# A change to a kernel

A Trainium2 kernel in raw Bass. Each change is traced through the code before it is run; then its result is given, and at the end why.

## The inputs

From the reference program:

~~~python
D_MODEL = 1024
BATCH = 1
SEQ = 512
DEPTH = 2
PLE_DIM = 256
HEAD_DIM = 64
CHUNK = 128
A_HEADS = 4
A_WIDTH = A_HEADS * HEAD_DIM
B_HEADS = 6
B_WIDTH = B_HEADS * HEAD_DIM
RET_THETA = 10000.0
C_HEADS = 6
C_KV_HEADS = 2
C_GROUP = C_HEADS // C_KV_HEADS
C_WIDTH = C_HEADS * HEAD_DIM
C_KV_WIDTH = C_KV_HEADS * HEAD_DIM
WINDOW = 128
ROPE_THETA = 500000.0
ROPE_DIM = HEAD_DIM // 4
MIX_WIDTH = A_WIDTH + B_WIDTH + C_WIDTH
IN_SIZES = (A_WIDTH, A_WIDTH, B_WIDTH, B_WIDTH, B_WIDTH, B_WIDTH, C_WIDTH, C_KV_WIDTH, C_KV_WIDTH)
IN_WIDTH = 2 * A_WIDTH + 4 * B_WIDTH + C_WIDTH + 2 * C_KV_WIDTH
D_FF = ((8 * D_MODEL + 3 * 256 - 1) // (3 * 256)) * 256
EPS = 1e-6
NEG_INF = -1e30
kernel_name = 'hymba_style_gmlp_retention_swa_hybrid'
_drawn_inputs = setup_inputs
def setup_inputs(seed: int = 0) -> dict:
    key = jax.random.key(seed)
    ks = jax.random.split(key, 19)
    f32 = jnp.float32
    def nrm(k, shape, scale):
        return jax.random.normal(k, shape, f32) * scale
    def gain(k, shape):
        return 1.0 + 0.1 * jax.random.normal(k, shape, f32)
    return {
        'x': nrm(ks[0], (BATCH, SEQ, D_MODEL), 1.0),
        'p': nrm(ks[1], (DEPTH, BATCH, SEQ, PLE_DIM), 1.0),
        'norm_mix_pre': gain(ks[2], (DEPTH, D_MODEL)),
        'w_in': nrm(ks[3], (DEPTH, D_MODEL, IN_WIDTH), D_MODEL ** -0.5),
        'gmlp_ln_w': gain(ks[4], (DEPTH, A_WIDTH)),
        'gmlp_ln_b': nrm(ks[5], (DEPTH, A_WIDTH), 0.02),
        'gmlp_ws': nrm(ks[6], (DEPTH, A_HEADS, CHUNK, CHUNK), CHUNK ** -0.5),
        'gmlp_bs': 1.0 + nrm(ks[7], (DEPTH, A_HEADS, CHUNK), 0.1),
        'ret_gn_w': gain(ks[8], (DEPTH, B_WIDTH)),
        'attn_sinks': nrm(ks[9], (DEPTH, C_HEADS), 0.5),
        'w_out': nrm(ks[10], (DEPTH, MIX_WIDTH, D_MODEL), MIX_WIDTH ** -0.5),
        'norm_mix_post': gain(ks[11], (DEPTH, D_MODEL)),
        'norm_ffn_pre': gain(ks[12], (DEPTH, D_MODEL)),
        'w_ffn_in': nrm(ks[13], (DEPTH, D_MODEL, 2 * D_FF), D_MODEL ** -0.5),
        'w_ffn_out': nrm(ks[14], (DEPTH, D_FF, D_MODEL), D_FF ** -0.5),
        'norm_ffn_post': gain(ks[15], (DEPTH, D_MODEL)),
        'w_ple_gate': nrm(ks[16], (DEPTH, D_MODEL, D_MODEL), D_MODEL ** -0.5),
        'w_ple_proj': nrm(ks[17], (DEPTH, PLE_DIM, D_MODEL), PLE_DIM ** -0.5),
        'ple_norm': gain(ks[18], (DEPTH, D_MODEL)),
    }
def setup_inputs(seed=0):
    import zlib
    import numpy as np
    out = dict(_drawn_inputs(seed))
    spreads = {}
    factors = {'gmlp_ln_b': 6.022, 'attn_sinks': 3.251}
    for name, (base, spread) in spreads.items():
        noise = np.random.default_rng([zlib.crc32(name.encode()), seed]).standard_normal(out[name].shape)
        drawn = base * np.exp(spread * noise) if base else spread * noise
        out[name] = jnp.asarray(drawn.astype(out[name].dtype))
    for name, factor in factors.items():
        out[name] = (out[name] * factor).astype(out[name].dtype)
    return out
~~~

## The kernel

This version passes the check below. Parts that the changes do not touch are left out, as marked.

~~~python
import numpy as np
import concourse.bass as bass
from concourse import mybir
F32 = mybir.dt.float32
F32R = mybir.dt.float32r
BF16 = mybir.dt.bfloat16
I32 = mybir.dt.int32
ALU = mybir.AluOpType
ACT = mybir.ActivationFunctionType
AX = mybir.AxisListType
P = 128
D = 1024
S = 512
TILES = S // P
KD = D // P
HD = 64
A_HEADS = 4
B_HEADS = 6
C_HEADS = 6
BW = B_HEADS * HD
AW = A_HEADS * HD
FF = 2816
FCH = FF // P
PLE = 256
EPS = 1e-6
NEG = -1e30
SLOTS = 3
RAWS = 3
PIECE = 1024
GROUPS = {
# ... lines 31 to 38 left out
GNAMES = list(GROUPS)
def plan_strips():
    strips = []
    for g, (_, width) in GROUPS.items():
        n = 1 if width == 256 else 2
        strips += [("in", g, i) for i in range(n)]
    strips += [("out", None, i) for i in (3, 2, 1, 0)]
    strips += [("ffn", None, j) for j in range(FCH)]
    strips += [("fo", None, i) for i in range(FCH // 2)]
    strips += [("ple", None, 0)]
    strips += [("gate", None, i) for i in range(4)]
    return strips
STRIPS = plan_strips()
NS = len(STRIPS)
SIDX = {s: i for i, s in enumerate(STRIPS)}
def plan_mixers():
    at = {}
    def put(u, *e):
        at.setdefault(u, []).append(e)
# ... lines 58 to 60 left out
        for step, name in ((0, "swa_cur"), (1, "swa_prev"), (4, "swa_PT"), (6, "swa_o"), (9, "swa_yT")):
            put(u + step, name, c)
        u = 34 + 4 * c
        for step, name in ((0, "ret_T"), (2, "ret_sc"), (3, "ret_o")):
# ... lines 65 to 71 left out
def plan_schedule(depth):
# ... lines 73 to 76 left out
    layer = 0
    def add(*e, lay=None):
        ev.append((layer if lay is None else lay, e))
    def mm(strip, m, lay=None):
        add("mm", strip, m, lay=lay)
    def close(strip):
        add("conv", SIDX[strip] + SLOTS)
    def tail(pair, renew, after):
# ... lines 85 to 102 left out
    for layer in range(depth):
# ... lines 104 to 202 left out
ACT_EVAC = ["ckv", "cq", "bv", "a", "bg"]
DVE_EVAC = ["bk", "bq"]
POSTS = ["mix", "ffn", "ple"]
TSTAGES = ["mix", "ffn", "gate"]
# ... lines 207 to 209 left out
    def angles(half, theta):
        inv = (1.0 / (f(theta) ** (np.arange(half, dtype=f) / f(half)))).astype(f)
        a = (pos[:, None] * inv[None, :]).astype(f).reshape(TILES, P, half).transpose(1, 0, 2)
        return np.cos(a).astype(f).reshape(P, -1), np.sin(a).astype(f).reshape(P, -1)
# ... lines 214 to 225 left out
TABLE_COLS = {}
# ... lines 227 to 231 left out
TABLE_W = _at
def build_trunk(nc, depth, x_in, p_t, pre_mix, w_in, ln_w, ln_b, ws_t, bs_t, gn_w, sinks, w_out,
                post_mix, pre_ffn, w_ffn_in, w_ffn_out, post_ffn, w_gate, w_ple, ple_norm,
                table, later, out):
    KB = 1024
    BASE = (nc.sbuf_base + 31) // 32 * 32
    def place(name, shape, dt, kb):
        return nc.alloc_sbuf_tensor_at(name, shape, dt, offset=BASE + int(kb * KB))
# ... lines 240 to 260 left out
    bv = place("bv", [P, TILES, BW], F32, 86)
# ... lines 262 to 294 left out
    def T_(name):
        a, b = TABLE_COLS[name]
        return tab[:, a:b]
    tiny_at = [0]
    def small(n):
        a = tiny_at[0]
        tiny_at[0] += n
        return tiny[:, a:a + n]
# ... lines 303 to 322 left out
    rvt = small(6)
    s_v, s_o, v_shift, v_sum = ([decay[:, m, i, :] for m in range(TILES)] for i in range(4))
    gmu = small(4)
    gvar = small(4)
    gvt = small(4)
    gr = [small(4) for _ in range(2)]
    banks = [nc.alloc_psum_tensor(f"bank{i}", [P, 512], F32) for i in range(8)]
    sems = {}
    def sem(name):
        sems[name] = nc.alloc_semaphore(name)
        return sems[name]
# ... lines 334 to 338 left out
    params_loaded = sem("params_loaded")
    ws_loaded = sem("ws_loaded")
    post_w_loaded = sem("post_w_loaded")
    pre_w_loaded = sem("pre_w_loaded")
    mix_col_loaded = sem("mix_col_loaded")
    ple_w_loaded = sem("ple_w_loaded")
    p_loaded = sem("p_loaded")
    stored = sem("stored")
    hi_ready = sem("hi_ready")
    lo_ready = sem("lo_ready")
    mm_done = sem("mm_done")
    x_T = sem("x_T")
    h_hi_ready = sem("h_hi_ready")
    h_lo_ready = sem("h_lo_ready")
    post_sq = sem("post_sq")
    post_r = sem("post_r")
    x_new = sem("x_new")
    ple_ready = sem("ple_ready")
    pre_sq = sem("pre_sq")
    pre_r = sem("pre_r")
    xn_ready = sem("xn_ready")
    evac_act = sem("evac_act")
    evac_dve = sem("evac_dve")
    ck_roped = sem("ck_roped")
    cq_roped = sem("cq_roped")
    b_roped = sem("b_roped")
    v_summed = sem("v_summed")
    v_shifted = sem("v_shifted")
    state_zero = sem("state_zero")
    swa_T = sem("swa_T")
    swa_cT = sem("swa_cT")
    swa_cur = sem("swa_cur")
    swa_S = sem("swa_S")
    swa_prev = sem("swa_prev")
    swa_m = sem("swa_m")
    swa_exp = sem("swa_exp")
    swa_PT = sem("swa_PT")
    swa_PTm = sem("swa_PTm")
    swa_o = sem("swa_o")
    swa_yr = sem("swa_yr")
    ret_T = sem("ret_T")
    ret_kqT = sem("ret_kqT")
    ret_sc = sem("ret_sc")
    ret_scm = sem("ret_scm")
    ret_o = sem("ret_o")
    ret_kv = sem("ret_kv")
    ret_state = sem("ret_state")
    ret_oread = sem("ret_oread")
    ret_v = sem("ret_v")
    ret_r = sem("ret_r")
    ret_yr = sem("ret_yr")
    y_T = sem("y_T")
    y_hi_ready = sem("y_hi_ready")
    y_lo_ready = sem("y_lo_ready")
    ws_ready = sem("ws_ready")
# ... lines 394 to 409 left out
    order_mm = {(layer, *e[1:]): i for i, (layer, e) in enumerate(
        [entry for entry in schedule if entry[1][0] == "mm"])}
    last_use = {layer * NS + SIDX[strip]: i for (layer, strip, _), i in order_mm.items()}
    order_yT = []
    for layer, e in schedule:
        if e[0] in ("swa_yT", "ret_yT", "gmlp_yT"):
            order_yT += [(layer, e)] * (2 if e[0] == "gmlp_yT" else 1)
    def y_count(layer, e):
        return len(order_yT) - order_yT[::-1].index((layer, e))
    order_T = [(layer, *e[1:]) for layer, e in schedule if e[0] == "T"]
    def t_count(layer, stage, m, half=1):
        return 2 * order_T.index((layer, stage, m)) + half + 1
    order_post = [(layer, *e[1:]) for layer, e in schedule if e[0] == "post"]
    def post_count(layer, stage, m):
        return order_post.index((layer, stage, m)) + 1
    def post_used(n):
        layer, stage, m = order_post[n - 1]
        if stage == "ple":
            return ple_ready, layer * TILES + m + 1
        return x_new, x_count(layer, stage, m)
    def x_count(layer, stage, m):
        return layer * 3 * TILES + TSTAGES.index(stage) * TILES + m + 1
    def pre_count(layer, stage, m):
        return layer * 2 * TILES + (TILES if stage == "ffn" else 0) + m + 1
    def xn_count(layer, m):
        return layer * TILES + m + 1
    def mm_count(layer, strip, m):
        return order_mm[(layer, strip, m)] + 1
    def used_count(g):
        return last_use[g] + 1
    def group_final(gname):
        n = 1 if GROUPS[gname][1] == 256 else 2
        return ("in", gname, n - 1)
    def evac(layer, gname, m):
        if gname in ACT_EVAC:
            return evac_act, layer * 4 * len(ACT_EVAC) + 4 * ACT_EVAC.index(gname) + m + 1
        return evac_dve, layer * 4 * len(DVE_EVAC) + 4 * DVE_EVAC.index(gname) + m + 1
    def pieces(g):
        layer, (kind, name, i) = g // NS, STRIPS[g % NS]
        def view(w, k0, kn, c0, cn):
            return w[layer, k0 * P:(k0 + kn) * P, c0:c0 + cn].rearrange("(k p) c -> p k c", p=P)
        if kind == "in":
            c0, width = GROUPS[name]
            kn = KD // (1 if width == 256 else 2)
            return [view(w_in, i * kn + j * kn // 2, kn // 2, c0, width) for j in range(2)]
        if kind == "ffn":
            return [view(w_ffn_in, 0, KD, j * FF + i * P, P) for j in range(2)]
        w = {"out": w_out, "fo": w_ffn_out, "gate": w_gate, "ple": w_ple}[kind]
        return [view(w, 2 * i + j, 1, 0, D) for j in range(2)]
    def piece_size(g):
        kind, name, _ = STRIPS[g % NS]
        return GROUPS[name][1] * (4 if GROUPS[name][1] == 256 else 2) if kind == "in" else PIECE
    def in_parts(g, j):
        kind, name, i = STRIPS[g % NS]
        n = piece_size(g)
        if kind == "out" and 2 <= 2 * i + j < 5:
            return [(slice(0, n), gn_col[:, 2 * i + j - 2:2 * i + j - 1])]
        if kind != "in":
            return [(slice(0, n), None)]
        width = GROUPS[name][1]
        kn = n // width
        k0 = (i * 2 + j) * kn
        return [(slice(k * width, (k + 1) * width), mix_col[:, k0 + k:k0 + k + 1]) for k in range(kn)]
    def swa_bank(c, g):
        return banks[4 + 2 * (c % 2) + g]
    def ret_y_bank(c):
        return banks[7] if c < TILES - 1 else banks[5]
    with nc.Block() as block:
        @block.sync
        def _(sp):
            def load_x(m):
                sp.dma_start(x[:, m, :], x_in[m * P:(m + 1) * P, :]).then_inc(x_loaded[m], 16)
# ... lines 482 to 484 left out
            for g in range(depth * NS):
                layer, s = divmod(g, NS)
                if s == 3:
                    if layer:
                        sp.wait_ge(mm_done, used_count((layer - 1) * NS + SIDX[("gate", None, 0)]))
                        sp.wait_ge(x_new, x_count(layer - 1, "ffn", 3))
                    sp.dma_start(wsT[:], ws_t[layer]).then_inc(ws_loaded, 16)
# ... lines 492 to 503 left out
                if s == SIDX[("ple", None, 0)]:
                    sp.wait_ge(mm_done, used_count(layer * NS + SIDX[("fo", None, 5)]))
                    sp.dma_start(ple_w[:], ple_norm[layer:layer + 1, :].partition_broadcast(P)).then_inc(ple_w_loaded, 16)
                    if layer + 1 < depth:
# ... lines 508 to 517 left out
                        load_x(1)
                    if q == 2:
                        load_x(2)
                        sp.dma_start(tab[:, P:TABLE_W], table[:, P:TABLE_W]).then_inc(table_loaded, 16)
                        load_x(3)
                        sp.dma_start(later_m[:], later).then_inc(consts_loaded, 16)
            for m in range(TILES):
                sp.wait_ge(x_new, x_count(depth - 1, "gate", m))
                sp.dma_start(out[m * P:(m + 1) * P, :], x[:, m, :]).then_inc(stored, 16)
            sp.wait_ge(stored, 16 * TILES)
        @block.tensor
        def _(pe):
            def mm3(out_ap, a_hi, a_lo, b_hi, b_lo, start, stop):
                pe.matmul(out_ap, a_hi, b_hi, start=start, stop=False, skip_group_check=True)
                pe.matmul(out_ap, a_hi, b_lo, start=False, stop=False, skip_group_check=True)
                return pe.matmul(out_ap, a_lo, b_hi, start=False, stop=stop, skip_group_check=True)
            def ts(m):
                return slice(m * P, (m + 1) * P)
            def mm_in(layer, g, strip, m):
                _, name, i = strip
                width = GROUPS[name][1]
                n = 1 if width == 256 else 2
                kn = KD // n
                if i == 0:
                    gi = GNAMES.index(name)
                    if gi:
                        pe.wait_ge(*evac(layer, GNAMES[gi - 1], m))
                    else:
                        pe.wait_ge(h_lo_ready, t_count(layer, "mix", m))
                hi = w_hi[g % SLOTS][:, 0:kn * width].rearrange("p (k c) -> p k c", k=kn)
                lo = w_lo[g % SLOTS][:, 0:kn * width].rearrange("p (k c) -> p k c", k=kn)
                for k in range(kn):
                    if k % (kn // 2) == 0:
                        pe.wait_ge(lo_ready, 2 * g + 1 + k // (kn // 2))
                    kk = i * kn + k
                    last = mm3(banks[m][:, 0:width], h_hi[:, kk, ts(m)], h_lo[:, kk, ts(m)],
                               hi[:, k, :], lo[:, k, :], kk == 0, kk == KD - 1)
                return last
            def mm_rows(a_hi, a_lo, k0, g, m, first, final):
                for k in range(2):
                    for half in range(2):
                        c = slice(k * D + half * 512, k * D + half * 512 + 512)
                        last = mm3(banks[2 * m + half][:, :], a_hi[:, k0 + k, ts(m)], a_lo[:, k0 + k, ts(m)],
                                   w_hi[g % SLOTS][:, c], w_lo[g % SLOTS][:, c],
                                   first and k == 0, final and k == 1)
                return last
            def mm_ffn(layer, g, strip, m):
                j = strip[2]
                cols = slice(0, S) if m is None else slice(m * S // 2, (m + 1) * S // 2)
                for part in range(2):
                    for k in range(KD):
                        c = slice(part * PIECE + k * P, part * PIECE + (k + 1) * P)
                        last = mm3(banks[2 * (j % 4) + part][:, cols], w_hi[g % SLOTS][:, c],
                                   w_lo[g % SLOTS][:, c], h_hi[:, k, cols], h_lo[:, k, cols],
                                   k == 0, k == KD - 1)
                return last
            def block_of(layer, strip, m):
                g = layer * NS + SIDX[strip]
                kind, _, i = strip
                if kind != "in":
                    pe.wait_ge(lo_ready, 2 * (g + 1))
                if kind == "in":
                    last = mm_in(layer, g, strip, m)
                elif kind == "out":
                    if i == 3:
                        if m < 2:
                            pe.wait_ge(*evac(layer, GNAMES[-1], 2 * m + 1))
                        if m == 2:
                            pe.wait_ge(y_lo_ready, y_count(layer, ("ret_yT", 3)))
# ... lines 587 to 591 left out
                elif kind == "ffn":
                    if m is not None:
                        pe.wait_ge(h_lo_ready, t_count(layer, "ffn", max(2 * m + 1, i)))
                    else:
                        if i >= 4:
                            pe.wait_ge(mid_lo_ready, layer * FCH + i - 3)
                        else:
                            pe.wait_ge(h_lo_ready, t_count(layer, "ffn", 3))
                    last = mm_ffn(layer, g, strip, m)
                elif kind == "fo":
                    if i == 0:
# ... lines 603 to 610 left out
                else:
                    if i == 0:
                        pe.wait_ge(ple_ready, layer * TILES + m + 1)
                    last = mm_rows(h_hi, h_lo, 2 * i, g, m, i == 0, i == 3)
                last.then_inc(mm_done, 1)
            def transposes(layer, stage, m):
                src = x[:, m, :]
# ... lines 618 to 633 left out
            def rows(g):
                return slice(HD * g, HD * (g + 1))
            pe.wait_ge(ident_loaded, 16)
            for layer, e in schedule:
# ... lines 638 to 670 left out
                elif kind == "swa_PT":
                    c = e[1]
                    pe.wait_ge(swa_exp, layer * TILES + c + 1)
                    for hh in range(C_HEADS):
                        last = pe.transpose(swa_bank(c, hh // 3)[:, (hh % 3) * P:(hh % 3 + 1) * P],
                                            prob[c % 2][:, hh, :], T_("ident"))
                    last.then_inc(swa_PT, 1)
                elif kind == "swa_o":
                    c = e[1]
                    pe.wait_ge(swa_PTm, layer * TILES + c + 1)
                    for hh in range(C_HEADS):
                        o = swa_bank(c, 0)[:, hh * HD:(hh + 1) * HD]
                        g = hh // 3
                        last = pe.matmul(o, ptl[c % 2][:, hh, :], cv[:, c, rows(g)], start=True, stop=(c == 0),
                                         skip_group_check=True)
                        if c:
                            last = pe.matmul(o, ptu[c % 2][:, hh, :], cv[:, c - 1, rows(g)], start=False,
                                             stop=True, skip_group_check=True)
                    last.then_inc(swa_o, 1)
# ... lines 690 to 695 left out
                                            T_("ident"))
                    last.then_inc(y_T, 1)
                elif kind == "ret_T":
                    c = e[1]
                    pe.wait_ge(b_roped, layer * 2 * TILES + TILES + c + 1)
                    if c:
                        pe.wait_ge(ret_oread, layer * TILES + c)
                        pe.wait_ge(ret_state, layer * 3 + c)
                    else:
                        pe.wait_ge(y_lo_ready, y_count(layer, ("swa_yT", 2)))
                    for i, src in enumerate((bk, bq)):
                        for j in range(3):
                            last = pe.transpose(banks[4 + i][:, j * P:(j + 1) * P],
                                                src[:, c, j * P:(j + 1) * P], T_("ident"))
                    last.then_inc(ret_T, 1)
                elif kind == "ret_sc":
                    c = e[1]
                    pe.wait_ge(ret_kqT, layer * TILES + c + 1)
                    for j in range(3):
                        for g in range(2):
                            last = pe.matmul(banks[4 + g][:, j * P:(j + 1) * P], kqT[rows(g), 0, j, :],
                                             kqT[rows(g), 1, j, :], start=True, stop=True,
                                             skip_group_check=True)
                    last.then_inc(ret_sc, 1)
                elif kind == "ret_o":
                    c = e[1]
                    pe.wait_ge(ret_scm, layer * TILES + c + 1)
                    if c == 0:
                        pe.wait_ge(evac_act, evac(layer, "bv", 3)[1])
                    else:
                        pe.wait_ge(ret_state, layer * 3 + c)
                    for j in range(3):
                        if c:
                            pe.matmul(banks[4][:, j * P:(j + 1) * P], kqT[:, 1, j, :], state[:, j, :],
                                      start=True, stop=False, skip_group_check=True)
                        for g in range(2):
                            cols = slice(j * P + g * HD, j * P + (g + 1) * HD)
                            last = pe.matmul(banks[4][:, cols], scm[:, g, j, :], bv[:, c, cols],
                                             start=(c == 0), stop=True, skip_group_check=True)
                    last.then_inc(ret_o, 1)
                    if c < TILES - 1:
                        for j in range(3):
                            last = pe.matmul(banks[5][:, j * P:(j + 1) * P], bk[:, c, j * P:(j + 1) * P],
                                             bv[:, c, j * P:(j + 1) * P], start=True, stop=True,
                                             skip_group_check=True)
                        last.then_inc(ret_kv, 1)
                elif kind == "ret_yT":
                    c = e[1]
                    pe.wait_ge(ret_yr, layer * TILES + c + 1)
                    if c == 0:
                        pe.wait_ge(y_lo_ready, y_count(layer, ("swa_yT", 3)))
                    elif c < TILES - 1:
                        pe.wait_ge(y_lo_ready, y_count(layer, ("ret_yT", c - 1)))
                    for k in range(3):
                        last = pe.transpose(ret_y_bank(c)[:, k * P:(k + 1) * P], ret_y[:, c, k * P:(k + 1) * P],
                                            T_("ident"))
                    last.then_inc(y_T, 1)
                elif kind == "gmlp_mix":
                    pe.wait_ge(gm_vn, layer * TILES + TILES)
                    pe.wait_ge(ws_ready, layer + 1)
                    pe.wait_ge(y_lo_ready, y_count(layer, ("ret_yT", 2)))
                    for hh in range(A_HEADS):
                        col = (hh % 2) * TILES * HD
                        last = pe.matmul(banks[6 + hh // 2][:, col:col + TILES * HD], wsT[:, hh, :],
                                         vn[:, :, hh * HD:(hh + 1) * HD], start=True, stop=True,
                                         skip_group_check=True)
                    last.then_inc(gm_mix, 1)
# ... lines 763 to 770 left out
        def _(act):
            def y_split(layer, e, bank, dst):
                n = y_count(layer, e)
                act.wait_ge(y_T, n)
                act.activation(dst, bank, ACT.Copy).then_inc(y_hi_ready, 1)
            def conv(g):
                if g >= depth * NS:
                    return
                n = piece_size(g)
                if g >= SLOTS:
                    act.wait_ge(mm_done, used_count(g - SLOTS))
                for j in range(2):
                    q = 2 * g + j
# ... lines 784 to 788 left out
                    for cols, col in in_parts(g, j):
                        last = act.activation(w_hi[g % SLOTS][:, j * n + cols.start:j * n + cols.stop],
                                              raw[q % RAWS][:, cols], ACT.Copy,
                                              scale=1.0 if col is None else col)
                    last.then_inc(hi_ready, 1)
            squares = [0, 0]
            def after_squares():
                if squares[0]:
                    act.wait_ge(pre_sq, squares[0])
                if squares[1]:
                    act.wait_ge(post_sq, squares[1])
# ... lines 800 to 813 left out
            def split_T(layer, stage, m):
                for half in range(2):
                    dst = h_hi[:, 4 * half:4 * half + 4, m * P:(m + 1) * P]
                    act.wait_ge(x_T, t_count(layer, stage, m, half))
                    src = banks[2 * m + half][:, :].rearrange("p (k t) -> p k t", k=4)
                    act.activation(dst, src, ACT.Copy).then_inc(h_hi_ready, 1)
            for layer, e in schedule:
                kind = e[0]
# ... lines 822 to 825 left out
                elif kind == "post":
                    _, stage, m = e
                    n = post_count(layer, stage, m)
                    strip = {"mix": ("out", None, 0), "ffn": ("fo", None, FCH // 2 - 1),
                             "ple": ("ple", None, 0)}[stage]
                    act.wait_ge(mm_done, mm_count(layer, strip, m))
                    if n > 2:
                        act.wait_ge(post_r, n - 2)
# ... lines 834 to 839 left out
                    if stage == "ffn" and m == 0:
                        act.wait_ge(p_loaded, 16 * (layer + 1))
                        act.activation(p_hi[:], p_raw[:], ACT.Copy).then_inc(p_hi_ready, 1)
                elif kind == "pre":
                    pre(layer, e[1], e[2])
                elif kind == "gated":
                    m = e[1]
                    act.wait_ge(mm_done, mm_count(layer, ("gate", None, 3), m))
                    if m or layer:
                        act.wait_ge(x_new, x_count(layer, "gate", m) - 1)
                    act.activation(sig[:, 0:512], banks[2 * m][:, :], ACT.Sigmoid)
                    act.activation(sig[:, 512:D], banks[2 * m + 1][:, :], ACT.Sigmoid).then_inc(sig_ready, 1)
                elif kind == "mid":
                    j = e[1]
                    act.wait_ge(mm_done, mm_count(layer, ("ffn", None, j), 1 if j < 3 else None))
                    if j or layer:
                        act.wait_ge(prod_ready, layer * FCH + j)
# ... lines 857 to 860 left out
                    act.activation(mid_hi[:, j, :], banks[2 * (j % 4) + 1][:, :],
                                   ACT.Copy).then_inc(mid_hi_ready, 1)
                elif kind == "swa_T":
                    c = e[1]
                    act.wait_ge(swa_T, layer * TILES + c + 1)
                    act.activation(cT[:, :, c * P:(c + 1) * P],
                                   banks[4][:, :].rearrange("p (k t) -> p k t", k=4),
                                   ACT.Copy).then_inc(swa_cT, 1)
                elif kind == "swa_cur":
                    c = e[1]
# ... lines 871 to 873 left out
                    for g in range(2):
                        last = act.activation(prob[c % 2][:, 3 * g:3 * g + 3, :],
                                              swa_bank(c, g)[:, 0:BW].rearrange("p (h t) -> p h t", h=3),
                                              ACT.Copy)
                    last.then_inc(swa_S, 1)
                elif kind == "swa_prev":
                    c = e[1]
                    act.wait_ge(swa_m, layer * TILES + c + 1)
                    for hh in range(C_HEADS):
                        act.activation(prob[c % 2][:, hh, :], prob[c % 2][:, hh, :], ACT.Exp, scale=HD ** -0.5,
                                       bias=negm[c % 2][:, hh:hh + 1],
                                       accum_out=lsum[c % 2][:, hh:hh + 1])
                    act.activation(esink[c % 2], dsink[c % 2], ACT.Exp).then_inc(swa_exp, 1)
                elif kind == "swa_yT":
# ... lines 888 to 890 left out
                elif kind == "ret_T":
                    c = e[1]
                    act.wait_ge(ret_T, layer * TILES + c + 1)
                    for i in range(2):
                        last = act.activation(kqT[:, i, :, :],
                                              banks[4 + i][:, 0:BW].rearrange("p (k t) -> p k t", k=3),
                                              ACT.Copy)
                    last.then_inc(ret_kqT, 1)
                elif kind == "ret_o":
                    c = e[1]
                    act.wait_ge(ret_o, layer * TILES + c + 1)
                    act.activation(ret_oc[:, c, :], banks[4][:, 0:BW], ACT.Copy)
                    if c or layer:
                        act.wait_ge(ret_v, layer * TILES + c)
                    act.activation(ret_sq[:], banks[4][:, 0:BW], ACT.Square).then_inc(ret_oread, 1)
                elif kind == "ret_yT":
                    c = e[1]
                    y_split(layer, e, ret_y_bank(c)[:, 0:BW].rearrange("p (k t) -> p k t", k=3),
                            y_hi[:, 2:5, c * P:(c + 1) * P])
                elif kind == "gmlp_yT":
                    n = y_count(layer, e)
                    for k in range(2):
                        act.wait_ge(y_T, n - 1 + k)
                        act.activation(y_hi[:, k, :], banks[6 + k][:, :], ACT.Copy).then_inc(y_hi_ready, 1)
                elif kind == "mm" and e[1][0] == "in":
                    _, strip, m = e
                    name = strip[1]
                    if strip != group_final(name) or name not in ACT_EVAC:
                        continue
                    act.wait_ge(mm_done, mm_count(layer, strip, m))
                    if name == "ckv":
                        act.wait_ge(pre_r, pre_count(layer, "mix", m))
                        act.activation(ck[:, m, :], banks[m][:, 0:P], ACT.Copy, scale=r_mix[m])
                        act.activation(cv[:, m, :], banks[m][:, P:2 * P], ACT.Copy, scale=r_mix[m]).then_inc(evac_act, 1)
                    elif name == "cq":
                        if m >= 2:
                            act.wait_ge(swa_T, layer * TILES + m - 1)
                        act.activation(cq[m % 2][:].rearrange("p (j g d) -> p g j d", j=3, g=2),
                                       banks[m][:, 0:BW].rearrange("p (g j d) -> p g j d", j=3, g=2),
                                       ACT.Copy, scale=r_mix[m]).then_inc(evac_act, 1)
                    elif name == "bv":
                        act.wait_ge(v_shifted, layer * TILES + m + 1)
                        for hh in range(B_HEADS):
                            c = slice(hh * HD, (hh + 1) * HD)
                            last = act.activation(bv[:, m, c], banks[m][:, c], ACT.Identity,
                                                  bias=v_shift[m][:, hh:hh + 1], scale=s_v[m][:, hh:hh + 1])
                        last.then_inc(evac_act, 1)
                    elif name == "bg":
                        act.activation(bg[:, m, :], banks[m][:, 0:BW], ACT.Silu, scale=r_mix[m]).then_inc(evac_act, 1)
                    else:
                        if m == 0:
                            act.wait_ge(swa_prev, (layer + 1) * 3)
                        act.activation(uv[:, m, :], banks[m][:, :], ACT.Gelu_apprx_tanh,
                                       scale=r_mix[m]).then_inc(evac_act, 1)
        @block.gpsimd
        def _(pool):
            steps = [0]
            def step(ins):
                steps[0] += 1
                ins.then_inc(pool_step, 1)
                pool.wait_ge(pool_step, steps[0])
            pool.memset(half_neg, -0.5).then_inc(pool_init, 1)
            pool.memset(neg_big, NEG).then_inc(pool_init, 1)
            pool.wait_ge(pool_init, 2)
            def pre(layer, stage, m):
                n = pre_count(layer, stage, m)
                pool.wait_ge(pre_sq, n)
                if stage == "ffn" and xn_count(layer, m) > 2:
                    pool.wait_ge(xn_ready, xn_count(layer, m) - 2)
                if n > 1:
                    pool.wait_ge(pre_r, n - 1)
                step(pool.tensor_scalar(t_pre, ss_pre[n % 2], EPS, None, ALU.add))
                last = pool.tensor_tensor(r_mix[m] if stage == "mix" else r_pre[n % 2], t_pre, half_neg[:, 0:1],
                                          ALU.pow)
                last.then_inc(pre_r, 1)
                if stage == "mix":
                    h = slice(m * B_HEADS, (m + 1) * B_HEADS)
                    pool.wait_ge(pre_r, n)
                    if n == 1:
                        pool.wait_ge(table_loaded, 16)
                    pool.tensor_scalar(s_v[m], T_("ks")[:, h], r_mix[m], r_mix[m], ALU.mult, ALU.mult)
                    step(pool.tensor_scalar(s_o[m], T_("qs")[:, h], r_mix[m], None, ALU.mult))
            for layer, e in schedule:
                kind = e[0]
                if kind == "post":
                    n = post_count(layer, e[1], e[2])
                    pool.wait_ge(post_sq, 2 * n)
                    if n > 2:
                        pool.wait_ge(*post_used(n - 2))
                    if n > 1:
                        pool.wait_ge(post_r, n - 1)
                    step(pool.tensor_scalar(t_post, ss_post[n % 2][:, 0:1], ss_post[n % 2][:, 1:2], EPS,
                                            ALU.add, ALU.add))
                    pool.tensor_tensor(r_post[n % 2], t_post, half_neg[:, 0:1], ALU.pow).then_inc(post_r, 1)
                elif kind == "pre":
                    pre(layer, e[1], e[2])
                elif kind == "swa_cur" and e[1] == 0:
                    if layer:
                        pool.wait_ge(x_new, x_count(layer - 1, "ffn", 3))
                    pool.memset(state[:], 0.0).then_inc(state_zero, 1)
                    pool.wait_ge(ws_loaded, 16 * (layer + 1))
                    pool.affine_select(out=wsT[:], in_=wsT[:], compare_op=ALU.is_ge, fill=0.0, base=0,
                                       pattern=[[0, A_HEADS], [1, P]],
                                       channel_multiplier=-1).then_inc(ws_ready, 1)
                elif kind == "mm" and e[1] == group_final("bv"):
                    m = e[2]
                    pool.wait_ge(v_summed, layer * TILES + m + 1)
                    step(pool.tensor_scalar(v_shift[m], v_sum[m], -1.0 / HD, None, ALU.mult))
                    pool.tensor_tensor(v_shift[m], v_shift[m], s_v[m], ALU.mult).then_inc(v_shifted, 1)
                elif kind == "ret_o":
                    c = e[1]
                    n = layer * TILES + c + 1
                    oc = ret_oc[:, c, :].rearrange("p (h d) -> p h d", h=6)
                    pool.wait_ge(ret_v, n)
                    if n > 1:
                        pool.wait_ge(ret_r, n - 1)
                    step(pool.tensor_tensor(rvt, rvar[c], s_o[c], ALU.mult))
                    step(pool.tensor_tensor(rvt, rvt, s_o[c], ALU.mult))
                    step(pool.tensor_scalar(rvt, rvt, 1.0 / HD, EPS, ALU.mult, ALU.add))
                    step(pool.tensor_tensor(rr, rvt, half_neg, ALU.pow))
                    step(pool.tensor_tensor(rr, rr, s_o[c], ALU.mult))
                    pool.tensor_tensor(oc, oc, rr[:, :, None].to_broadcast([P, 6, HD]), ALU.mult).then_inc(ret_r, 1)
                elif kind == "gmlp_v":
                    n = layer * TILES + e[1] + 1
                    pool.wait_ge(gm_v, n)
                    if n > 2:
                        pool.wait_ge(gm_vn, n - 2)
                    if n > 1:
                        pool.wait_ge(gm_r, n - 1)
                    step(pool.tensor_scalar(gvt, gvar, 1.0 / HD, EPS, ALU.mult, ALU.add))
                    pool.tensor_tensor(gr[e[1] % 2], gvt, half_neg[:, 0:A_HEADS], ALU.pow).then_inc(gm_r, 1)
        @block.vector
        def _(dve):
            counts = {}
            def done(ins, signal):
                counts[signal.name] = counts.get(signal.name, 0) + 1
                ins.then_inc(signal, 1)
                return signal, counts[signal.name]
            def landed(token):
                if token:
                    dve.wait_ge(*token)
            def step(ins):
                landed(done(ins, dve_step))
            def heads(ap, n):
                return ap.rearrange("p (h d) -> p h d", h=n)
            def conv(g):
# ... lines 1037 to 1039 left out
                for j in range(2):
# ... lines 1041 to 1044 left out
                    for cols, col in in_parts(g, j):
                        if col is None:
                            last = dve.tensor_tensor(lo, raw[q % RAWS][:, cols], hi, ALU.subtract)
                        else:
                            last = dve.scalar_tensor_tensor(out=lo[:, cols], in0=raw[q % RAWS][:, cols],
                                                            scalar=col, in1=hi[:, cols],
                                                            op0=ALU.mult, op1=ALU.subtract)
                    done(last, lo_ready)
            def pre(layer, m):
                n = pre_count(layer, "ffn", m)
                dve.wait_ge(pre_r, n)
                if xn_count(layer, m) > 2:
                    lay, r = divmod(xn_count(layer, m) - 3, TILES)
                    dve.wait_ge(x_T, t_count(lay, "ffn", r))
                dve.wait_ge(pre_w_loaded, 16 * (layer + 1))
                done(dve.scalar_tensor_tensor(out=xn[(xn_count(layer, m) - 1) % 2][:], in0=x[:, m, :],
                                              scalar=r_pre[n % 2], in1=pre_w[:], op0=ALU.mult, op1=ALU.mult), xn_ready)
            def rope_full(layer, which, m):
                dst = (bk, bq)[which]
                xr = banks[m][:, 0:BW].rearrange("p (h s d) -> p h s d", h=6, s=2)
                ar = rope_a[:].rearrange("p (h s d) -> p h s d", h=6, s=2)
                br = rope_b[:].rearrange("p (h s d) -> p h s d", h=6, s=2)
                cos = T_("rcos")[:, m * 32:(m + 1) * 32][:, None, None, :].to_broadcast([P, 6, 2, 32])
                sin = T_("rsin")[:, m * 32:(m + 1) * 32][:, None, None, :].to_broadcast([P, 6, 2, 32])
                landed(spent.get("rope"))
                dve.tensor_tensor(ar, xr, cos, ALU.mult)
                landed(done(dve.tensor_tensor(br, xr, sin, ALU.mult), evac_dve))
                o = dst[:, m, :].rearrange("p (h s d) -> p h s d", h=6, s=2)
                dve.tensor_tensor(o[:, :, 0, :], ar[:, :, 0, :], br[:, :, 1, :], ALU.subtract)
                spent["rope"] = done(dve.tensor_tensor(o[:, :, 1, :], ar[:, :, 1, :], br[:, :, 0, :], ALU.add), b_roped)
            def rope_part(buf, n, m, signal):
                xr = heads(buf, n)[:, :, 0:16].rearrange("p h (s d) -> p h s d", s=2)
                ar = rope_a[:, 0:16 * n].rearrange("p (h s d) -> p h s d", h=n, s=2)
                br = rope_b[:, 0:16 * n].rearrange("p (h s d) -> p h s d", h=n, s=2)
                landed(spent.get("rope"))
                cos = T_("scos")[:, m * 8:(m + 1) * 8][:, None, None, :].to_broadcast([P, n, 2, 8])
                sin = T_("ssin")[:, m * 8:(m + 1) * 8][:, None, None, :].to_broadcast([P, n, 2, 8])
                dve.tensor_tensor(ar, xr, cos, ALU.mult)
                step(dve.tensor_tensor(br, xr, sin, ALU.mult))
                dve.tensor_tensor(xr[:, :, 0, :], ar[:, :, 0, :], br[:, :, 1, :], ALU.subtract)
                spent["rope"] = done(dve.tensor_tensor(xr[:, :, 1, :], ar[:, :, 1, :], br[:, :, 0, :], ALU.add), signal)
            def y_split(layer, e, bank, hi, lo):
                dve.wait_ge(y_hi_ready, y_count(layer, e))
                done(dve.tensor_tensor(lo, bank, hi.bitcast(F32), ALU.subtract), y_lo_ready)
            def mask3(ap):
                return ap[:, None, :].to_broadcast([P, 3, P])
            dve.wait_ge(pool_init, 2)
            spent = {}
            def split_T(layer, stage, m):
                for half in range(2):
                    src = banks[2 * m + half][:, :].rearrange("p (k t) -> p k t", k=4)
                    hi = h_hi[:, 4 * half:4 * half + 4, m * P:(m + 1) * P]
                    lo = h_lo[:, 4 * half:4 * half + 4, m * P:(m + 1) * P]
                    dve.wait_ge(h_hi_ready, t_count(layer, stage, m, half))
                    done(dve.tensor_tensor(lo, src, hi.bitcast(F32), ALU.subtract), h_lo_ready)
            for layer, e in schedule:
# ... lines 1101 to 1200 left out
                elif kind == "ret_o":
                    c = e[1]
                    if c < TILES - 1:
# ... lines 1204 to 1206 left out
                        landed(spent.get("state"))
                        for r in (slice(0, HD), slice(HD, P)):
                            st = state[r, :, r]
                            kv = banks[5][:, 0:BW].rearrange("p (j e) -> p j e", j=3)[r, :, r]
                            last = dve.tensor_tensor(st, st, kv, ALU.add)
                        spent["state"] = done(last, ret_state)
                    dve.wait_ge(ret_oread, layer * TILES + c + 1)
                    done(dve.tensor_reduce(rvar[c], heads(ret_sq[:], 6), AX.X, ALU.add), ret_v)
                elif kind == "ret_norm":
                    c = e[1]
                    dve.wait_ge(evac_act, evac(layer, "bg", c)[1])
                    dve.wait_ge(ret_r, layer * TILES + c + 1)
                    done(dve.tensor_tensor(ret_y[:, c, :], ret_oc[:, c, :], bg[:, c, :], ALU.mult), ret_yr)
                elif kind == "ret_yT":
                    c = e[1]
                    y_split(layer, e, ret_y_bank(c)[:, 0:BW].rearrange("p (k t) -> p k t", k=3),
                            y_hi[:, 2:5, c * P:(c + 1) * P], y_lo[:, 2:5, c * P:(c + 1) * P])
                elif kind == "gmlp_v":
                    m = e[1]
                    dve.wait_ge(evac_act, evac(layer, "a", m)[1])
                    v = heads(uv[:, m, AW:2 * AW], A_HEADS)
                    step(dve.tensor_reduce(gmu, v, AX.X, ALU.add))
                    step(dve.tensor_scalar(gmu, gmu, 1.0 / HD, None, ALU.mult))
                    step(dve.tensor_tensor(heads(vn[:, m, :], A_HEADS), v,
                                           gmu[:, :, None].to_broadcast([P, A_HEADS, HD]), ALU.subtract))
                    step(dve.tensor_tensor(vsq[:], vn[:, m, :], vn[:, m, :], ALU.mult))
                    if m or layer:
                        dve.wait_ge(gm_r, layer * TILES + m)
                    done(dve.tensor_reduce(gvar, heads(vsq[:], A_HEADS), AX.X, ALU.add), gm_v)
                elif kind == "gmlp_n":
                    m = e[1]
                    dve.wait_ge(gm_r, layer * TILES + m + 1)
                    vch = heads(vn[:, m, :], A_HEADS)
                    step(dve.tensor_tensor(vch, vch, gr[m % 2][:, :, None].to_broadcast([P, A_HEADS, HD]),
                                           ALU.mult))
                    step(dve.tensor_tensor(vn[:, m, :], vn[:, m, :], lnw[:], ALU.mult))
                    done(dve.tensor_tensor(vn[:, m, :], vn[:, m, :], lnb[:], ALU.add), gm_vn)
                elif kind == "gmlp_mix":
                    dve.wait_ge(gm_mix, layer + 1)
                    for b in range(2):
                        mixed = banks[6 + b][:, :].rearrange("p (h c d) -> p h c d", h=2, c=TILES)
                        bias = bs[:, 2 * b:2 * b + 2, None, None].to_broadcast([P, 2, TILES, HD])
                        both = vn[:, :, 2 * b * HD:(2 * b + 2) * HD].rearrange("p c (h d) -> p h c d", h=2)
                        biased = done(dve.tensor_tensor(both, mixed, bias, ALU.add), dve_step)
                    landed(biased)
                    u = uv[:, :, 0:AW]
                    done(dve.tensor_tensor(u, u, vn[:], ALU.mult), gm_ya)
                elif kind == "gmlp_yT":
                    n = y_count(layer, e)
                    for k in range(2):
                        dve.wait_ge(y_hi_ready, n - 1 + k)
                        done(dve.tensor_tensor(y_lo[:, k, :], banks[6 + k][:, :], y_hi[:, k, :].bitcast(F32),
                                          ALU.subtract), y_lo_ready)
                elif kind == "mm" and e[1][0] == "in":
                    _, strip, m = e
                    name = strip[1]
                    if strip != group_final(name):
                        continue
                    if name == "ckv":
                        dve.wait_ge(table_loaded, 16)
                        dve.wait_ge(evac_act, evac(layer, name, m)[1])
                        rope_part(ck[:, m, :], 2, m, ck_roped)
                    elif name == "cq":
                        dve.wait_ge(evac_act, evac(layer, name, m)[1])
                        rope_part(cq[m % 2][:], 6, m, cq_roped)
                    elif name == "bv":
                        dve.wait_ge(mm_done, mm_count(layer, strip, m))
                        done(dve.tensor_reduce(v_sum[m], heads(banks[m][:, 0:BW], 6), AX.X, ALU.add), v_summed)
                    elif name in DVE_EVAC:
                        dve.wait_ge(mm_done, mm_count(layer, strip, m))
                        rope_full(layer, DVE_EVAC.index(name), m)
_ORDER = ["x_in", "p_t", "pre_mix", "w_in", "ln_w", "ln_b", "ws_t", "bs_t", "gn_w", "sinks", "w_out",
          "post_mix", "pre_ffn", "w_ffn_in", "w_ffn_out", "post_ffn", "w_gate", "w_ple", "ple_norm",
          "table", "later"]
def kernel(x, p, norm_mix_pre, w_in, gmlp_ln_w, gmlp_ln_b, gmlp_ws, gmlp_bs, ret_gn_w, attn_sinks,
           w_out, norm_mix_post, norm_ffn_pre, w_ffn_in, w_ffn_out, norm_ffn_post, w_ple_gate,
           w_ple_proj, ple_norm):
    import concourse.bacc as bacc
    from concourse.bass_utils import run_bass_kernel_spmd
    depth = w_in.shape[0]
    table, later = small_tables()
    values = {
        "x_in": np.asarray(x)[0],
        "p_t": np.asarray(p)[:, 0].transpose(0, 2, 1),
        "pre_mix": np.asarray(norm_mix_pre).reshape(depth, KD, P).transpose(0, 2, 1), "pre_ffn": norm_ffn_pre,
        "w_in": w_in, "ln_w": gmlp_ln_w, "ln_b": gmlp_ln_b,
        "ws_t": np.asarray(gmlp_ws).transpose(0, 3, 1, 2),
        "bs_t": np.asarray(gmlp_bs).transpose(0, 2, 1),
        "gn_w": np.asarray(ret_gn_w).reshape(depth, 3, P).transpose(0, 2, 1), "sinks": attn_sinks, "w_out": w_out, "post_mix": norm_mix_post,
        "w_ffn_in": w_ffn_in, "w_ffn_out": w_ffn_out, "post_ffn": norm_ffn_post,
        "w_gate": w_ple_gate, "w_ple": w_ple_proj, "ple_norm": ple_norm,
        "table": table, "later": later,
    }
    nc = bacc.Bacc("TRN2", target_bir_lowering=False, num_devices=1)
    arrays, args = {}, []
    for name in _ORDER:
        a = np.ascontiguousarray(values[name])
        arrays[f"in_{name}"] = a
        args.append(nc.dram_tensor(f"in_{name}", a.shape, mybir.dt.from_np(a.dtype), kind="ExternalInput").ap())
    out = nc.dram_tensor("out", [S, D], F32, kind="ExternalOutput").ap()
# ... lines 1307 to 1310 left out
~~~

## The check

Each version is built for the chip and then run in the instruction-level simulator with its race detector on. The run must end, and the outputs must be finite and agree with the reference within bounds. A version can fail by a data race, a semaphore race, a deadlock, NaN or inf, wrong values, a read of memory that it has not written, or a refusal by the build. The simulator fills memory that was never written with NaN and refuses most reads of bytes that still belong to an earlier tile. The race detector takes semaphore waits and drains, with what follows from them, as order. Queue order serves between TensorE's matmuls and transposes, except in the row-tile case below; on another engine it does not order a compute instruction's write after an earlier compute instruction's read, whatever the distance. It also counts as data races, when nothing orders them, two engines on one PSUM bank and 32-partition quadrant, reads included; two matmuls from different row tiles of one tiling mode into one bank and quadrant; and two Pool instructions in which different Q7 cores both read or both write the same 16 partitions, the cores being counted from each operand's start partition. A wait on an engine's compute instruction covers its earlier compute instructions. Most reads of SBUF or PSUM bytes last written under another tensor's name are refused, padding included.

## Change 1, to the kernel above

~~~diff
--- before.py
+++ after.py
@@ -363,7 +363,7 @@
     cq_roped = sem("cq_roped")
     b_roped = sem("b_roped")
     v_summed = sem("v_summed")
-    v_shifted = sem("v_shifted")
+    v_ready = sem("v_ready")
     state_zero = sem("state_zero")
     swa_T = sem("swa_T")
     swa_cT = sem("swa_cT")
@@ -720,9 +720,8 @@
                 elif kind == "ret_o":
                     c = e[1]
                     pe.wait_ge(ret_scm, layer * TILES + c + 1)
-                    if c == 0:
-                        pe.wait_ge(evac_act, evac(layer, "bv", 3)[1])
-                    else:
+                    pe.wait_ge(v_ready, layer * TILES + c + 1)
+                    if c:
                         pe.wait_ge(ret_state, layer * 3 + c)
                     for j in range(3):
                         if c:
@@ -929,12 +928,7 @@
                                        banks[m][:, 0:BW].rearrange("p (g j d) -> p g j d", j=3, g=2),
                                        ACT.Copy, scale=r_mix[m]).then_inc(evac_act, 1)
                     elif name == "bv":
-                        act.wait_ge(v_shifted, layer * TILES + m + 1)
-                        for hh in range(B_HEADS):
-                            c = slice(hh * HD, (hh + 1) * HD)
-                            last = act.activation(bv[:, m, c], banks[m][:, c], ACT.Identity,
-                                                  bias=v_shift[m][:, hh:hh + 1], scale=s_v[m][:, hh:hh + 1])
-                        last.then_inc(evac_act, 1)
+                        act.activation(bv[:, m, :], banks[m][:, 0:BW], ACT.Copy).then_inc(evac_act, 1)
                     elif name == "bg":
                         act.activation(bg[:, m, :], banks[m][:, 0:BW], ACT.Silu, scale=r_mix[m]).then_inc(evac_act, 1)
                     else:
@@ -995,8 +989,11 @@
                 elif kind == "mm" and e[1] == group_final("bv"):
                     m = e[2]
                     pool.wait_ge(v_summed, layer * TILES + m + 1)
+                    v = bv[:, m, :].rearrange("p (h d) -> p h d", h=6)
                     step(pool.tensor_scalar(v_shift[m], v_sum[m], -1.0 / HD, None, ALU.mult))
-                    pool.tensor_tensor(v_shift[m], v_shift[m], s_v[m], ALU.mult).then_inc(v_shifted, 1)
+                    pool.wait_ge(evac_act, evac(layer, "bv", m)[1])
+                    step(pool.tensor_tensor(v, v, v_shift[m][:, :, None].to_broadcast([P, 6, HD]), ALU.add))
+                    pool.tensor_tensor(v, v, s_v[m][:, :, None].to_broadcast([P, 6, HD]), ALU.mult).then_inc(v_ready, 1)
                 elif kind == "ret_o":
                     c = e[1]
                     n = layer * TILES + c + 1
@@ -1270,8 +1267,8 @@
                         dve.wait_ge(evac_act, evac(layer, name, m)[1])
                         rope_part(cq[m % 2][:], 6, m, cq_roped)
                     elif name == "bv":
-                        dve.wait_ge(mm_done, mm_count(layer, strip, m))
-                        done(dve.tensor_reduce(v_sum[m], heads(banks[m][:, 0:BW], 6), AX.X, ALU.add), v_summed)
+                        dve.wait_ge(evac_act, evac(layer, name, m)[1])
+                        done(dve.tensor_reduce(v_sum[m], heads(bv[:, m, :], 6), AX.X, ALU.add), v_summed)
                     elif name in DVE_EVAC:
                         dve.wait_ge(mm_done, mm_count(layer, strip, m))
                         rope_full(layer, DVE_EVAC.index(name), m)
~~~

### Trace

1. The hunks, in order.
 - Semaphore `v_shifted` becomes `v_ready`.
 - PE `ret_o`: the wait on `evac_act` for bv tile 3 (c = 0 only) becomes `v_ready >= layer*4+c+1` for every c. The `ret_state` wait stays for c > 0.
 - ACT bv: the `v_shifted` wait and six Identity activations become one Copy of `banks[m][:, 0:BW]` into `bv[:, m, :]`, incrementing `evac_act` once.
 - Pool bv: forms `v_shift`, waits for `evac_act`, adds in place on `bv`, multiplies by `s_v` in place, and increments `v_ready`.
 - DVE bv: waits for `evac_act` instead of `mm_done`, and reduces `bv[:, m, :]` instead of the bank.

2. Values. The old result was `s_v*x + (-sum/64)*s_v`. The new one is `(x + (-sum/64))*s_v`. `step(pool.tensor_scalar(v_shift[m], v_sum[m], -1.0 / HD, None, ALU.mult))` leaves the negative mean, which is added and not subtracted. The view `p (h d)` with h = 6 and d = 64 spans 384 columns, and `[:, :, None].to_broadcast([P, 6, HD])` repeats each head's scalar. The two forms differ only in fp32 rounding.

3. ACT copy. Does it still wait for the matmul? The common line `act.wait_ge(mm_done, mm_count(layer, strip, m))` stands above the name branches, and only the final strip reaches it. The copy therefore reads finished sums. The destination is F32, so nothing is rounded before the DVE reduction. The increment stays at one per m: for layer 0, bv has index 2 in `ACT_EVAC`, giving values 9, 10, 11 and 12. Layer 1 gives 29 to 32.

4. PSUM. DVE formerly read bank m, and ACT's increment came after that through Pool. Can the next group now overwrite the bank too early? Its first strip waits for `evac(layer, GNAMES[gi - 1], m)`, which is the ACT copy, now the bank's only reader. DVE and Pool read SBUF bv, so no second engine touches banks 0 to 3 for this group. Pool has no PSUM operand, as the Trainium skill's PSUM page demands.

5. DVE. For m = 0 of layer 0, `dve.wait_ge(evac_act, 9)` precedes the reduction of `bv[:, 0, :]`, whose 384 columns the copy wrote. For m = 3 the value is 12. Only ACT is printed incrementing `evac_act`, in stream order, so 9 cannot be met by a later copy alone. The bytes are written under the name bv before the read.

6. Pool, m = 0. `v_summed >= 1` means DVE has finished reading bv tile 0, so the in-place add cannot overtake the reduction. The `evac_act >= 9` wait covers the ACT write directly. The add is wrapped in `step`, so the multiply reads completed bytes. This matters because the race detector takes semaphore waits and drains as order, and not the queue order of Pool's compute instructions. Here every operand also starts at partition 0, so core k stays on its own partitions. `s_v[m]` was written before `step(... s_o[m] ...)`, and the wait on that later instruction covers it. For m = 1 to 3 the tiles and scalars are disjoint.

7. Legality on Pool. Both new instructions are SBUF fp32 `tensor_tensor` with a broadcast second input, add or mult, with shape [128, 6, 64] on all three operands. GPSIMD has an ordinary elementwise path for this. Two-dimensional free patterns with a zero inner step fit the instruction's operand layout. No allocation grows.

8. PE `ret_o`. c = 0 needs bv tile 0, both for the output and for `ret_kv`, and `v_ready >= 1` covers Pool's multiply. c = 1 and 2 wait for 2 and 3. c = 3 waits for 4 and reads tile 3 only. In layer 1 the values are 5 to 8. Only Pool increments `v_ready`, after a wait per tile. Each `ret_o` reads just `bv[:, c, ...]`, so dropping the tile 3 wait at c = 0 exposes no other tile.

9. What else did the dropped wait order? Banks 4 and 5 before `ret_o` are released by `ret_scm`, which remains. ACT's `ret_oc` write follows PE's `ret_o`, whose `v_ready` chain still includes a DVE `v_summed`. The old chain reached v_summed 4 at c = 0; the new one reaches 1. Reductions for tiles 1 to 3 touch only bv and `v_sum`, neither written by `ret_o`.

10. What else did ACT's `v_shifted` wait order? It placed the bv write after DVE's earlier work. Two strips form bv, since its width of 384 is not 256. Before the final strip reaches m = 0, PE's first strip has waited on the previous group's evacuation for all four tiles, if strips run whole. The schedule is left out, as are most placements; no printed buffer overlapping bv at 86 KB is in use there. ACT's scales `r_mix[m]` are waited for through `pre_r` at ckv, and the uv write keeps its `swa_prev` wait.

11. Layer 1 reuse of bv. ACT's new copy follows layer 1 `mm_done`, which on PE follows layer 0 `ret_o` with c = 3, and that waited for `v_ready >= 4`. So Pool's read and write of tiles 0 to 3 in layer 0, and DVE's read before them, are finished. PE's own reads of bv are earlier instructions covered by the same increment. Any later tenant of those bytes that was ordered after PE's reads is also ordered after Pool.

12. Small buffers across layers. DVE's layer 1 write of `v_sum[m]` follows layer 1 `evac_act`, and through step 11 follows Pool's layer 0 read. Pool rewrites `s_v[m]` and `v_shift[m]` in layer 1. Its layer 0 reads of them came before many `step` waits, for example those in `ret_o`, and a wait on a later instruction covers the earlier ones.

13. Deadlock. The direction between ACT and DVE is reversed, so is there a cycle? The new chain for each m is PE, ACT copy, DVE reduction, Pool arithmetic, then PE at `ret_o`. No link goes from DVE or Pool back to ACT for the same tile. The old code required bv tile 3 at `ret_o` c = 0 on PE, and the engines walk one schedule, so all four bv events precede the first `ret_o`. Pool's `swa_cur` waits on `ws_loaded` and `x_new` are unchanged. No wait can point forward among the printed lines.

14. Left-out lines might name `v_shifted` or wait on bv's `evac_act` for its final contents; the printed readers of final bv are only PE's `ret_o` matmuls, all behind `v_ready`. Weighing the whole, no fault emerges. The riskiest new access is Pool's in-place add on `bv` against DVE's reduction and ACT's copy, closed by `pool.wait_ge(v_summed, layer * TILES + m + 1)` and the `evac_act` wait. The cross-layer overwrite is closed by `pe.wait_ge(v_ready, layer * TILES + c + 1)`. The forecast is a pass, with hidden placement as the remaining doubt.

Verdict before the run: it passes the check (chance of passing: 91 in 100).

### Result

The version passed the check. It also gave the right result on a Trainium2 chip.

## Why change 1 passed

A near version failed with a data race:

~~~text
PsumBankConflict: PSUM bank conflict (core 0): DVE READ(bank0) and the earlier Activation READ(bank0) both use PSUM bank 0, partitions 0-31, and nothing orders them: the earlier instruction is Activation instruction #115 and engine DVE is only synchronized with Activation instructions through #114.
Prior Instruction I-8008 : ACT Activation wait:S[mm_done]>=33 out=[dt.float32@bv_76_set:[[1536, 128], [1, 384]]] in=[dt.float32@bank0_set:[[512, 128], [1, 384]], 0, 1, 0] func=ActivationFunctionType.Copy  update:S[evac_act]++1
[cut]
~~~

From that version to this one:

~~~diff
--- before.py
+++ after.py
@@ -543,6 +543,4 @@
                     if gi:
                         pe.wait_ge(*evac(layer, GNAMES[gi - 1], m))
-                        if GNAMES[gi - 1] == "bv":
-                            pe.wait_ge(v_summed, layer * TILES + m + 1)
                     else:
                         pe.wait_ge(h_lo_ready, t_count(layer, "mix", m))
@@ -1270,6 +1268,6 @@
                         rope_part(cq[m % 2][:], 6, m, cq_roped)
                     elif name == "bv":
-                        dve.wait_ge(mm_done, mm_count(layer, strip, m))
-                        done(dve.tensor_reduce(v_sum[m], heads(banks[m][:, 0:BW], 6), AX.X, ALU.add), v_summed)
+                        dve.wait_ge(evac_act, evac(layer, name, m)[1])
+                        done(dve.tensor_reduce(v_sum[m], heads(bv[:, m, :], 6), AX.X, ALU.add), v_summed)
                     elif name in DVE_EVAC:
                         dve.wait_ge(mm_done, mm_count(layer, strip, m))
~~~

The rule comes from the check, the message and the Trainium skill's PSUM page: two engines may not touch one PSUM bank and quadrant unordered, two reads included. The change was most exposed here, because it removes ACT's `act.wait_ge(v_shifted, ...)`. In the kernel before the change, DVE reduced `banks[m]` after `mm_done`, and Pool's `v_shifted`, which follows `v_summed`, held ACT's read until that reduction was done.

With the wait gone, a DVE reduction still gated on `mm_done` starts on the same event as ACT's Copy. The near version kept exactly that. Its message names the DVE READ of bank0 against Activation instruction #115, I-8008, which waits `mm_done>=33`, reads bank0 and increments `evac_act`. DVE was synchronized only through #114.

This version has `dve.wait_ge(evac_act, evac(layer, name, m)[1])` and reduces `heads(bv[:, m, :], 6)`. DVE leaves the bank altogether, and the same wait orders its SBUF read after ACT's write. Pool's in-place add then waits for `v_summed` and `evac_act`, and PE reads bv only after `v_ready`. PE's next-group wait on `evac_act` covers the bank's last reader. The PSUM page records ScalarE-read with VectorE-read collisions on the chip; no chip run of the near version is shown.

The trace in hindsight. The forecast was right. Step 4 decided it: the ACT copy is "now the bank's only reader", with DVE and Pool working on SBUF bv. Step 5 supplies the wait that orders the DVE read, and step 6 keeps Pool's overwrite behind it. The recounted `evac_act` values are 9 to 12 in layer 0 and 29 to 32 in layer 1, as written. Steps 10 and 13 leaned on the left-out schedule, and steps 10 and 14 on left-out placements. The pass settles, for this program, the doubts about hidden overlap, a forward wait and the legality of Pool's broadcast operands; the chip run gave the right result.

To carry over. When a change removes a wait that kept one engine's PSUM read behind another's, check that the two engines no longer share the bank or are ordered by a new wait, even if both only read.
